# A change to a kernel

A Trainium2 kernel in Tile. Each change is traced through the code before it is run; then its result is given, and at the end why.

## The inputs

From the reference program:

~~~python
D_MODEL = 1024
BATCH = 1
SEQ = 2048
DEPTH = 1
DEC_BATCH = 8
DEC_SEQ = 8
PAST_LEN = 16384
PAGE_SIZE = 128
MIX_W = D_MODEL
CONV_W = MIX_W // 2
RWKV_W = MIX_W - CONV_W
HEAD_DIM = 64
N_HEADS_RWKV = RWKV_W // HEAD_DIM
N_CONV_GROUPS = CONV_W // HEAD_DIM
CONV_K = 3
DECAY_LORA = 64
A_LORA = 64
CONV_COLS = 4 * CONV_W
RWKV_COLS = 4 * RWKV_W + DECAY_LORA + A_LORA
IN_COLS = CONV_COLS + RWKV_COLS
RMS_EPS = 1e-6
GN_EPS = 64e-5
DECAY_SCALE = math.exp(-0.5)
kernel_name = "hybrid_shortconv_rwkv7_decode_step"
_first_inputs = setup_inputs
_narrow_inputs = setup_inputs
_drawn_inputs = setup_inputs
def setup_inputs(seed: int = 0) -> dict:
    key = jax.random.key(seed)
    ks = jax.random.split(key, 24)
    f = jnp.float32
    nrm = lambda i, shape, s: jax.random.normal(ks[i], shape, f) * s
    return {
        "x_prompt": nrm(0, (BATCH, SEQ, D_MODEL), 1.0),
        "x_sample": nrm(1, (DEC_BATCH, DEC_SEQ, D_MODEL), 1.0),
        "state_conv": nrm(2, (DEPTH, DEC_BATCH, CONV_K - 1, CONV_W), 1.0),
        "state_shift": nrm(3, (DEPTH, DEC_BATCH, D_MODEL), 1.0),
        "state_wkv": nrm(4, (DEPTH, DEC_BATCH, N_HEADS_RWKV, HEAD_DIM, HEAD_DIM), 0.5),
        "norm_g": 1.0 + nrm(5, (DEPTH, D_MODEL), 0.02),
        "w_in": nrm(6, (DEPTH, D_MODEL, IN_COLS), D_MODEL ** -0.5),
        "mu_shift": jax.random.uniform(ks[7], (DEPTH, RWKV_COLS), f, 0.0, 1.0),
        "conv_w": nrm(8, (DEPTH, CONV_K, CONV_W), CONV_K ** -0.5),
        "w_dec2": nrm(9, (DEPTH, DECAY_LORA, RWKV_W), 0.1),
        "w0": nrm(10, (DEPTH, RWKV_W), 0.5) + 1.0,
        "w_a2": nrm(11, (DEPTH, A_LORA, RWKV_W), 0.1),
        "a0": nrm(12, (DEPTH, RWKV_W), 0.1),
        "k_k": 0.85 + nrm(13, (DEPTH, RWKV_W), 0.05),
        "k_a": 1.0 + nrm(14, (DEPTH, RWKV_W), 0.05),
        "r_k": nrm(15, (DEPTH, N_HEADS_RWKV, HEAD_DIM), 0.1),
        "lnx_g": 1.0 + nrm(16, (DEPTH, RWKV_W), 0.02),
        "lnx_b": nrm(17, (DEPTH, RWKV_W), 0.02),
        "w_out": nrm(18, (DEPTH, MIX_W, D_MODEL), MIX_W ** -0.5),
        "final_norm_g": 1.0 + nrm(19, (D_MODEL,), 0.02),
    }
def setup_inputs(seed=0):
    import zlib
    import numpy as np
    out = dict(_first_inputs(seed))
    spreads = {}
    factors = {}
    for name, (base, spread) in spreads.items():
        noise = np.random.default_rng([zlib.crc32(name.encode()), seed]).standard_normal(out[name].shape)
        drawn = base * np.exp(spread * noise) if base else spread * noise
        out[name] = __import__('jax').numpy.asarray(drawn.astype(out[name].dtype))
    for name, factor in factors.items():
        out[name] = (out[name] * factor).astype(out[name].dtype)
    return out
def setup_inputs(seed=0):
    out = dict(_narrow_inputs(seed))
    wider = {'k_k': 6.25, 'lnx_g': 10.43, 'lnx_b': 11.02, 'final_norm_g': 3.19}
    for name, times in wider.items():
        mean = out[name].mean()
        out[name] = (mean + times * (out[name] - mean)).astype(out[name].dtype)
    return out
def setup_inputs(seed=0):
    import zlib
    import numpy as np
    out = dict(_drawn_inputs(seed))
    spreads = {}
    factors = {}
    for name, (base, spread) in spreads.items():
        noise = np.random.default_rng([zlib.crc32(name.encode()), seed]).standard_normal(out[name].shape)
        drawn = base * np.exp(spread * noise) if base else spread * noise
        out[name] = __import__('jax').numpy.asarray(drawn.astype(out[name].dtype))
    for name, factor in factors.items():
        out[name] = (out[name] * factor).astype(out[name].dtype)
    return out
~~~

## The kernel

This version passes the check below.

~~~python
import math
from contextlib import ExitStack
import concourse.bass as bass
import concourse.tile as tile
from concourse import mybir
from concourse._compat import with_exitstack
F32 = mybir.dt.float32
F32R = mybir.dt.float32r
BF16 = mybir.dt.bfloat16
I32 = mybir.dt.int32
AF = mybir.ActivationFunctionType
ALU = mybir.AluOpType
PSUM = bass.MemoryType.PSUM
DRAM = bass.MemoryType.DRAM
D = 1024
CW = 512
HD = 64
KT = D // 128
SEQ = 2048
NB, NS = 8, 8
SAMP = NB * NS
NPAIR = 4
CH = 64
HALF = SEQ // 2
CONV_COLS = 4 * CW
DS = math.exp(-0.5)
RMS_EPS = 1e-6
GN_EPS = 64e-5
MAGIC = float(0x5F3759DF)
TW = 388
C_ID, C_MASK, C_SMASK, C_BONES, C_HSEL, C_SCM, C_SCS, C_BM = 0, 128, 256, 384, 512, 514, 898, 962
NCONST = 970
P_MU, P_KK, P_KA, P_RK, P_LG, P_LB, P_W0, P_A0, P_CW = 0, 17, 21, 25, 29, 33, 37, 41, 45
NPRM = 57
def constants():
    import numpy as np
    c = np.zeros((128, NCONST), np.float32)
    p = np.arange(128)
    s = p % 64
    t = np.arange(64)
    c[:, C_ID:C_ID + 128] = p[:, None] == p[None, :]
    strict = (s[:, None] < t[None, :])
    incl = (s[:, None] <= t[None, :])
    same = (s[:, None] // 8 == t[None, :] // 8)
    c[:, C_MASK:C_MASK + 64] = strict
    c[:, C_MASK + 64:C_MASK + 128] = incl
    c[:, C_SMASK:C_SMASK + 64] = strict & same
    c[:, C_SMASK + 64:C_SMASK + 128] = incl & same
    c[:, C_BONES:C_BONES + 128] = (p[:, None] // 64) == (p[None, :] // 64)
    c[:, C_HSEL] = p < 64
    c[:, C_HSEL + 1] = p >= 64
    c[:, C_SCM:C_SCM + 384] = (np.arange(384) % 64 != 0)[None, :]
    c[:, C_SCS:C_SCS + 64] = (t % 8 != 0)[None, :]
    c[:, C_BM:C_BM + 8] = (s[:, None] // 8) == np.arange(8)[None, :]
    return c
class Blk:
    def __init__(self, i, cols, c0, np_, p0, samp, base):
        self.i, self.cols, self.c0, self.np, self.p0, self.samp = i, cols, c0, np_, p0, samp
        self.o = base + p0
        self.t0 = 0 if samp else self.o
        self.nt = np_ + (SAMP if samp else 0)
        self.ch0 = p0 // CH
        self.nch = np_ // CH
def half_blocks(hf):
    if hf == 0:
        return [Blk(0, 330, 74, 256, 0, True, SAMP), Blk(1, 384, 0, 384, 256, False, SAMP),
                Blk(2, 384, 0, 384, 640, False, SAMP)]
    return [Blk(0, 256, 0, 256, 0, False, 0), Blk(1, 384, 0, 384, 256, False, 0),
            Blk(2, 384, 0, 384, 640, False, 0)]
@with_exitstack
def trunk_kernel(ctx, tc, I, O):
    nc = tc.nc
    act, dve, pe, pool, sync = nc.scalar, nc.vector, nc.tensor, nc.gpsimd, nc.sync
    pools = {}
    for nm in ("const", "xn", "w", "half", "pair", "tmp", "small", "ch"):
        pools[nm] = ctx.enter_context(tc.tile_pool(name=nm, bufs=1))
    psum = ctx.enter_context(tc.tile_pool(name="psum", bufs=1, space=PSUM))
    dram = ctx.enter_context(tc.tile_pool(name="dram", bufs=1, space=DRAM))
    cnt = [0]
    def T(pool, shape, tag, bufs=1, dt=F32):
        cnt[0] += 1
        return pools[pool].tile(shape, dt, tag=tag, bufs=bufs, name=f"{tag}_{cnt[0]}")
    def PS(shape, tag, bufs):
        cnt[0] += 1
        return psum.tile(shape, F32, tag=tag, bufs=bufs, name=f"{tag}_{cnt[0]}")
    def AX(shape):
        return PS(shape, "ax", 2)
    def CX(shape):
        return PS(shape, "cx", 1)
    def tmp():
        return T("tmp", [128, TW], "t", 7)
    def copy(out, in_, scale=1.0, bias=0.0):
        act.activation(out=out, in_=in_, func=AF.Copy, scale=scale, bias=bias)
    def stt(out, in0, scalar, in1, op0=ALU.mult, op1=ALU.mult):
        dve.scalar_tensor_tensor(out=out, in0=in0, scalar=scalar, in1=in1, op0=op0, op1=op1)
    def tt(out, in0, in1, op):
        dve.tensor_tensor(out=out, in0=in0, in1=in1, op=op)
    def mul(out, in0, in1):
        tt(out, in0, in1, ALU.mult)
    def mm(out, lhsT, rhs, start=True, stop=True):
        pe.matmul(out, lhsT=lhsT, rhs=rhs, start=start, stop=stop)
    yd = [[dram.tile([D, bl.nt], F32, name=f"yd{hf}{bl.i}") for bl in half_blocks(hf)] for hf in range(2)]
    cst = T("const", [128, NCONST], "cst")
    sync.dma_start(out=cst, in_=I["consts"])
    ident = cst[:, C_ID:C_ID + 128]
    bones = cst[:, C_BONES:C_BONES + 128]
    hsel = cst[:, C_HSEL:C_HSEL + 2]
    bmask = cst[:, C_BM:C_BM + 8]
    def rowtile():
        return T("half", [128, HALF + SAMP], "la", 1)[:, :D]
    prow = T("ch", [128, 9 * 64], "c2", 4)[:NPRM, :128]
    for col, nm, n in ((P_MU, "mu_shift", 17), (P_KK, "k_k", 4), (P_KA, "k_a", 4), (P_LG, "lnx_g", 4),
                       (P_LB, "lnx_b", 4), (P_W0, "w0", 4), (P_A0, "a0", 4)):
        act.dma_start(out=prow[col:col + n, :], in_=I[nm].rearrange("a (t p) -> (a t) p", p=128))
    act.dma_start(out=prow[P_RK:P_RK + 4, :], in_=I["r_k"].rearrange("a (t h) d -> (a t) (h d)", h=2))
    act.dma_start(out=prow[P_CW:P_CW + 12, :], in_=I["conv_w"].rearrange("a c (t p) -> (a c t) p", p=128))
    wda = T("const", [128, CW], "wda")
    act.dma_start(out=wda[0:64, :], in_=I["w_dec2"].rearrange("a k c -> (a k) c"))
    act.dma_start(out=wda[64:128, :], in_=I["w_a2"].rearrange("a k c -> (a k) c"))
    scr = T("ch", [128, 9 * 64], "c2", 4)[:16, :CW]
    act.dma_start(out=scr, in_=I["state_conv"].rearrange("a b k c -> (a b k) c"))
    prm = T("const", [128, NPRM], "prm")
    pp = AX([128, NPRM])
    pe.transpose(out=pp, in_=prow, identity=ident[:NPRM, :NPRM])
    copy(prm, pp)
    stc = T("const", [128, 4, 16], "stc")
    pp = AX([128, 4, 16])
    for g in range(4):
        pe.transpose(out=pp[:, g, :], in_=scr[:, g * 128:(g + 1) * 128], identity=ident[:16, :16])
    copy(stc, pp)
    def pcol(base, i):
        return prm[:, base + i:base + i + 1]
    omm = T("const", [128, 17], "omm")
    dve.tensor_scalar(out=omm, in0=prm[:, P_MU:P_MU + 17], scalar1=-1.0, scalar2=1.0, op0=ALU.mult, op1=ALU.add)
    nkk = T("const", [128, 4], "nkk")
    dve.tensor_scalar(out=nkk, in0=prm[:, P_KK:P_KK + 4], scalar1=-1.0, scalar2=None, op0=ALU.mult)
    hwa = T("const", [128, 8], "hwa")
    dve.tensor_scalar(out=hwa, in0=prm[:, P_W0:P_W0 + 8], scalar1=0.5, scalar2=None, op0=ALU.mult)
    hka = T("const", [128, 4], "hka")
    dve.tensor_scalar(out=hka, in0=prm[:, P_KA:P_KA + 4], scalar1=0.5, scalar2=None, op0=ALU.mult)
    c0 = T("const", [128, 4], "c0")
    dve.tensor_scalar(out=c0, in0=hka, scalar1=-1.0, scalar2=1.0, op0=ALU.mult, op1=ALU.add)
    carry = T("const", [128, 17], "carry")
    ucarry = T("const", [128, 4, 2], "ucarry")
    pool.memset(ucarry, 0.0)
    sst = []
    for p in range(NPAIR):
        t = T("const", [128, 64], f"sst{p}")
        pool.memset(t, 0.0)
        sst.append(t)
    def rsqrt(x, n, rows=128, tag="x"):
        w = 9 if tag == "g" else 1
        y = T("small", [128, w], "nwy" + tag, 2)[:rows, :n]
        a = T("small", [128, w], "nwa" + tag, 2)[:rows, :n]
        dve.tensor_scalar(out=a.bitcast(I32), in0=x.bitcast(I32), scalar1=1, scalar2=None,
                          op0=ALU.logical_shift_right)
        dve.tensor_scalar(out=y.bitcast(I32), in0=a.bitcast(I32), scalar1=-1.0, scalar2=MAGIC,
                          op0=ALU.mult, op1=ALU.add)
        for _ in range(3):
            mul(a, y, y)
            stt(a, a, -0.5, x)
            stt(y, a, 1.5, y, ALU.add, ALU.mult)
        return y
    def norm_rows(src, rows, grow):
        xt = T("half", [128, 1108], "hp", 4)[:, :D][:rows]
        sync.dma_start(out=xt, in_=src)
        junk = T("w", [128, D], "wr", 2, BF16)[:rows]
        ss = T("small", [128, 1], "ss", 2)[:rows]
        act.activation(out=junk, in_=xt, func=AF.Square, accum_out=ss)
        dve.tensor_scalar(out=ss, in0=ss, scalar1=1.0 / D, scalar2=RMS_EPS, op0=ALU.mult, op1=ALU.add)
        r = rsqrt(ss, 1, rows)
        stt(xt, xt, r, grow[:rows])
        return xt
    def split(hi, lo, src, eng=dve):
        copy(hi, src)
        eng.tensor_tensor(out=lo, in0=src, in1=hi.bitcast(F32), op=ALU.subtract)
    def xprep(hf):
        grow = rowtile()
        sync.dma_start(out=grow, in_=I["norm_g"].partition_broadcast(128).rearrange("p a d -> p (a d)"))
        xh, xl = [], []
        for bl in half_blocks(hf):
            h = T("xn", [128, KT, bl.cols], f"xh{bl.i}", 1, F32R)
            l = T("xn", [128, KT, bl.cols], f"xl{bl.i}", 1, F32R)
            xh.append(h)
            xl.append(l)
            if bl.samp:
                pool.memset(h[:, :, 72:74].bitcast(F32), 0.0)
                pool.memset(l[:, :, 72:74].bitcast(F32), 0.0)
                sr = T("half", [128, 1108], "hp", 4)[:, :D][:NB]
                sync.dma_start(out=sr, in_=I["state_shift"].rearrange("a b d -> (a b) d"))
                ps = AX([128, KT, NB])
                for k in range(KT):
                    pe.transpose(out=ps[:, k, :], in_=sr[:, k * 128:(k + 1) * 128], identity=ident[:NB, :NB])
                hv = h[:, :, 0:72].rearrange("p k (b j) -> p k b j", j=9)
                lv = l[:, :, 0:72].rearrange("p k (b j) -> p k b j", j=9)
                split(hv[:, :, :, 0], lv[:, :, :, 0], ps)
                xt = norm_rows(I["x_sample"].rearrange("b t d -> (b t) d"), SAMP, grow)
                for b in range(NB):
                    act.dma_start(out=O["shift_s"][0, b:b + 1, :], in_=xt[b * 8 + 7:b * 8 + 8, :])
                ps = AX([128, KT, SAMP])
                for k in range(KT):
                    pe.transpose(out=ps[:, k, :], in_=xt[:, k * 128:(k + 1) * 128], identity=ident[:SAMP, :SAMP])
                for k in range(KT):
                    split(hv[:, k, :, 1:9], lv[:, k, :, 1:9], ps[:, k, :].rearrange("p (b j) -> p b j", j=8))
            for i in range(bl.np // 128):
                tok = hf * HALF + bl.p0 + i * 128
                xt = norm_rows(I["x_prompt"][0, tok:tok + 128, :], 128, grow)
                if tok + 128 == SEQ:
                    act.dma_start(out=O["shift_p"][0], in_=xt[127:128, :])
                o = bl.c0 + i * 128
                for q in range(2):
                    ps = AX([128, 4, 128])
                    for k in range(4):
                        kk = q * 4 + k
                        pe.transpose(out=ps[:, k, :], in_=xt[:, kk * 128:(kk + 1) * 128], identity=ident)
                    split(h[:, q * 4:q * 4 + 4, o:o + 128], l[:, q * 4:q * 4 + 4, o:o + 128], ps)
        return xh, xl
    def load_w(src):
        wh = T("w", [128, KT, 128], "wh", 2, F32R)
        wl = T("w", [128, KT, 128], "wl", 2, F32R)
        for q in range(2):
            wr = T("w", [128, 4, 128], "wr", 2)
            sync.dma_start(out=wr, in_=src[q * 512:(q + 1) * 512, :].rearrange("(k p) c -> p k c", p=128))
            split(wh[:, q * 4:q * 4 + 4, :], wl[:, q * 4:q * 4 + 4, :], wr, pool)
        return wh, wl
    def project(xs, hf, *tiles):
        ws = [load_w(I["w_in"][0, :, col:col + 128]) for col, _ in tiles]
        for bl in half_blocks(hf):
            for (wh, wl), (_, evac) in zip(ws, tiles):
                xh, xl = xs[0][bl.i], xs[1][bl.i]
                ps = PS([128, bl.cols], "pj", 2)
                for k in range(KT):
                    mm(ps, wh[:, k, :], xh[:, k, :], start=(k == 0), stop=False)
                    mm(ps, wh[:, k, :], xl[:, k, :], start=False, stop=False)
                    mm(ps, wl[:, k, :], xh[:, k, :], start=False, stop=(k == KT - 1))
                evac(bl, ps)
                yield
    def s9(ap):
        return ap[:, 0:72].rearrange("p (b j) -> p b j", j=9)
    def s8(ap):
        return ap[:, 0:64].rearrange("p (b j) -> p b j", j=8)
    def conv_group(xs, hf, g):
        sp = 80 if hf == 0 else 0
        u = T("half", [128, 1108], "hp", 4)
        z = T("half", [128, 1108], "hp", 4)
        us = u[:, 0:80].rearrange("p (b j) -> p b j", j=10)
        up = u[:, sp:sp + 2 + HALF]
        def ev_h(bl, ps):
            if bl.samp:
                copy(us[:, :, 2:10], s9(ps)[:, :, 1:9])
                copy(us[:, :, 0:2], stc[:, g, :].rearrange("p (b j) -> p b j", j=2))
            if bl.i == 0:
                copy(up[:, 0:2], ucarry[:, g, :])
            copy(up[:, 2 + bl.p0:2 + bl.p0 + bl.np], ps[:, bl.c0:bl.cols])
        def ev_c(bl, ps):
            if bl.samp:
                mul(us[:, :, 2:10], us[:, :, 2:10], s9(ps)[:, :, 1:9])
                for b in range(1):
                    zs = s8(z)
                    copy(zs, us[:, :, 0:8], scale=pcol(P_CW, g))
                    stt(zs, us[:, :, 1:9], pcol(P_CW, 4 + g), zs, ALU.mult, ALU.add)
                    stt(zs, us[:, :, 2:10], pcol(P_CW, 8 + g), zs, ALU.mult, ALU.add)
                cs = T("small", [128, 8, 2], "csv")
                copy(cs, us[:, :, 8:10])
                pt = AX([16, 128])
                pe.transpose(out=pt, in_=cs.rearrange("p b j -> p (b j)"), identity=ident)
                ct = tmp()[:16, :128]
                copy(ct, pt)
                act.dma_start(out=O["conv_s"].rearrange("a b k c -> (a b k) c")[:, g * 128:(g + 1) * 128], in_=ct)
            a, n = bl.p0, bl.np
            cur = up[:, 2 + a:2 + a + n]
            mul(cur, cur, ps[:, bl.c0:bl.cols])
            zp = z[:, bl.o:bl.o + n]
            copy(zp, up[:, a:a + n], scale=pcol(P_CW, g))
            stt(zp, up[:, a + 1:a + 1 + n], pcol(P_CW, 4 + g), zp, ALU.mult, ALU.add)
            stt(zp, cur, pcol(P_CW, 8 + g), zp, ALU.mult, ALU.add)
            if bl.i == 2:
                copy(ucarry[:, g, :], up[:, HALF:HALF + 2])
                if hf == 1:
                    pt = AX([2, 128])
                    pe.transpose(out=pt, in_=ucarry[:, g, :], identity=ident)
                    ct = tmp()[:16, :128][:2]
                    copy(ct, pt)
                    act.dma_start(out=O["conv_p"][0, 0, :, g * 128:(g + 1) * 128], in_=ct)
        def each(bl, fn):
            if bl.samp:
                fn(s8(z), lambda ps: s9(ps)[:, :, 1:9], lambda t: s8(t))
            fn(z[:, bl.o:bl.o + bl.np], lambda ps: ps[:, bl.c0:bl.cols], lambda t: t[:, 0:bl.np])
        def ev_b(bl, ps):
            each(bl, lambda zz, f, _: mul(zz, zz, f(ps)))
        def ev_g(bl, ps):
            def one(zz, f, ft):
                t = ft(tmp())
                act.activation(out=t, in_=f(ps), func=AF.Tanh, scale=0.5)
                stt(t, t, 1.0, f(ps), ALU.add, ALU.mult)
                mul(zz, zz, t)
            each(bl, one)
            sync.dma_start(out=yd[hf][bl.i][g * 128:(g + 1) * 128, :], in_=z[:, bl.t0:bl.t0 + bl.nt])
        yield from project(xs, hf, (g * 128, ev_h))
        yield from project(xs, hf, (2 * CW + g * 128, ev_c))
        yield from project(xs, hf, (CW + g * 128, ev_b))
        yield from project(xs, hf, (3 * CW + g * 128, ev_g))
    def shifter(hf, i, dst):
        state = {}
        def ev(bl, ps):
            mb = state.pop("mb", None)
            if mb is None:
                mb = tmp()
                if hf == 1:
                    copy(mb[:, 0:1], carry[:, i:i + 1])
            n = bl.cols
            copy(mb[:, 1:1 + n], ps, scale=pcol(P_MU, i))
            if bl.i < 2:
                nx = tmp()
                state["mb"] = nx
                copy(nx[:, 0:1], ps[:, n - 1:n], scale=pcol(P_MU, i))
            elif hf == 0:
                copy(carry[:, i:i + 1], mb[:, n:n + 1])
            om = omm[:, i:i + 1]
            out, after = dst(bl)
            if bl.samp:
                stt(s8(out), s9(ps)[:, :, 1:9], om, s9(mb[:, 1:])[:, :, 0:8], ALU.mult, ALU.add)
            po = SAMP if bl.samp else 0
            stt(out[:, po:po + bl.np], ps[:, bl.c0:n], om, mb[:, bl.c0:n], ALU.mult, ALU.add)
            if after is not None:
                after()
        return ev
    class Pair:
        def __init__(self, hf, p):
            self.hf, self.p = hf, p
    def heads():
        return ((0, slice(0, 64)), (1, slice(64, 128)))
    def rwkv_pair(S, xs, la):
        hf, p = S.hf, S.p
        S.stored = lambda bl: store_blocks(S, bl)
        samp = hf == 0
        S.cb = 1 if samp else 0
        cb = S.cb
        k = T("half", [128, 1108], "hp", 4)
        rr = T("half", [128, 1108], "hp", 4)
        W = T("half", [128, 1112], "hp3", 1)
        S.bls = half_blocks(hf)
        def btiles(tag, per, shape=None):
            return [T("pair", [128, per * mx], f"{tag}{i}", 1) if shape is None else
                    T("pair", [128, mx] + shape, f"{tag}{i}", 1) for i, mx in enumerate((5, 6, 6))]
        S.v, S.sg, S.bv = (btiles(t, 64) for t in ("v", "sg", "bv"))
        S.L = [btiles(f"L{h}", 0, [128]) for h in range(2)]
        S.AB = btiles("AB", 0, [128])
        S.bk = btiles("bk", 0, [2, 64])
        S.Q = T("small", [128, 17], "Q", 2)
        S.wc = T("small", [128, 16], "wc", 2)
        S.wcs = T("small", [128, 8], "wcs", 2) if samp else None
        Wp = W[:, 72 * cb:72 * cb + 16 * 65].rearrange("p (c j) -> p c j", j=65)
        Ws = W[:, 0:72].rearrange("p (b j) -> p b j", j=9)
        pool.memset(Wp[:, :, 0:1], 1.0)
        if samp:
            pool.memset(Ws[:, :, 0:1], 1.0)
        def parts(bl):
            r = []
            e = 0
            if bl.samp:
                r.append((0, SAMP, slice(0, 1), Ws, 8))
                e = 1
            r.append((bl.o, bl.np, slice(e, e + bl.nch), Wp[:, bl.ch0:bl.ch0 + bl.nch, :], 64))
            return r
        def after_k(bl):
            t0, nt = bl.t0, bl.nt
            pd, pa = AX([128, nt]), AX([128, nt])
            cs = slice(p * 128, (p + 1) * 128)
            mm(pd, wda[0:64, cs], la[0:64, t0:t0 + nt])
            mm(pa, wda[64:128, cs], la[64:128, t0:t0 + nt])
            td, ta, cum, wi, cc, sq = tmp(), tmp(), tmp(), tmp(), tmp(), tmp()
            kb = k[:, t0:t0 + nt]
            act.activation(out=td[:, :nt], in_=pd, func=AF.Tanh, scale=0.5, bias=hwa[:, p:p + 1])
            copy(td[:, :nt], td[:, :nt], scale=0.5, bias=0.5)
            act.activation(out=ta[:, :nt], in_=pa, func=AF.Tanh, scale=0.5, bias=hwa[:, 4 + p:5 + p])
            act.activation(out=cc[:, :nt], in_=ta[:, :nt], func=AF.Identity, scale=hka[:, p:p + 1],
                           bias=c0[:, p:p + 1])
            copy(ta[:, :nt], ta[:, :nt], scale=0.5, bias=0.5)
            for o, n, chs, Wv, j in parts(bl):
                a = o - t0
                m = cst[:, C_SCS:C_SCS + n] if j == 8 else cst[:, C_SCM:C_SCM + n]
                dve.tensor_tensor_scan(out=cum[:, a:a + n], data0=m, data1=td[:, a:a + n], initial=0.0,
                                       op0=ALU.mult, op1=ALU.add)
                act.activation(out=Wv[:, :, 1:j + 1], in_=cum[:, a:a + n].rearrange("p (c j) -> p c j", j=j),
                               func=AF.Exp, scale=-DS)
                if j == 8:
                    copy(S.wcs, Wv[:, :, j])
                else:
                    copy(S.wc[:, bl.ch0:bl.ch0 + bl.nch], Wv[:, :, j])
            act.activation(out=wi[:, :nt], in_=cum[:, :nt], func=AF.Exp, scale=DS)
            act.activation(out=sq[:, :nt], in_=kb, func=AF.Square, scale=pcol(P_KK, p))
            pq = AX([128, 4, 2])
            for j in range(bl.nch // 2):
                a = (SAMP if bl.samp else 0) + j * 128
                mm(pq[:, j, :], sq[:, a:a + 128], hsel)
            if bl.samp:
                mm(pq[0:64, 3, :], sq[:, 0:64], hsel)
            h2 = bl.nch // 2
            for h, hs in heads():
                for par in range(2):
                    qv = S.Q[hs, cb + bl.ch0:cb + bl.ch0 + bl.nch].rearrange("p (c r) -> p c r", r=2)[:, :, par]
                    dve.tensor_scalar(out=qv, in0=pq[par * 64:par * 64 + 64, 0:h2, h], scalar1=1e-24, scalar2=None,
                                      op0=ALU.max)
                if bl.samp:
                    dve.tensor_scalar(out=S.Q[hs, 0:1], in0=pq[0:64, 3, h:h + 1], scalar1=1e-24, scalar2=None,
                                      op0=ALU.max)
            qa = (0 if bl.samp else cb + bl.ch0)
            qb = cb + bl.ch0 + bl.nch
            dve.reciprocal(out=S.Q[:, qa:qb], in_=S.Q[:, qa:qb])
            stt(ta[:, :nt], kb, pcol(P_KK, p), ta[:, :nt])
            for o, n, chs, Wv, j in parts(bl):
                a = o - t0
                lo = S.L[0][bl.i][:, chs, 0:64]
                if j == 8:
                    lo = lo.rearrange("p c (b j) -> p (c b) j", j=8)
                stt(lo, k[:, o:o + n].rearrange("p (c j) -> p c j", j=j), nkk[:, p:p + 1], Wv[:, :, 0:j])
                for h, hs in heads():
                    mul(S.bk[bl.i][hs, chs, h, :], ta[hs, a:a + n].rearrange("p (c j) -> p c j", j=64),
                        wi[hs, a:a + n].rearrange("p (c j) -> p c j", j=64))
            mul(kb, kb, cc[:, :nt])
            for o, n, chs, Wv, j in parts(bl):
                a = o - t0
                for h, hs in heads():
                    mul(S.bk[bl.i][hs, chs, 1 - h, :], k[hs, o:o + n].rearrange("p (c j) -> p c j", j=64),
                        wi[hs, a:a + n].rearrange("p (c j) -> p c j", j=64))
        def amat(bl, ca, n, smask=False):
            c0_ = C_SMASK if smask else C_MASK
            L, AB, bk = [S.L[h][bl.i] for h in range(2)], S.AB[bl.i], S.bk[bl.i]
            for h, hs in heads():
                pa = AX([128, n, 128])
                for i in range(n):
                    mm(pa[:, i, :], bk[hs, ca + i].rearrange("p a t -> p (a t)"), L[h][hs, ca + i, :])
                os_ = slice(64, 128) if h == 0 else slice(0, 64)
                for rows, dst in ((hs, AB), (os_, L[h])):
                    m = cst[rows, c0_:c0_ + 128].unsqueeze(1).to_broadcast([64, n, 128])
                    mul(dst[rows, ca:ca + n, :], pa[rows], m)
            ab = AB[:, ca:ca + n, 0:64]
            q0 = ca if bl.samp else cb + bl.ch0 + ca
            mul(ab, ab, S.Q[:, q0:q0 + n].unsqueeze(2).to_broadcast([128, n, 64]))
        def after_r(bl):
            t0, nt = bl.t0, bl.nt
            for o, n, chs, Wv, j in parts(bl):
                lo = S.L[0][bl.i][:, chs, 64:128]
                if j == 8:
                    lo = lo.rearrange("p c (b j) -> p (c b) j", j=8)
                mul(lo, rr[:, o:o + n].rearrange("p (c j) -> p c j", j=j), Wv[:, :, 1:j + 1])
                copy(S.L[1][bl.i][64:128, chs, :], S.L[0][bl.i][64:128, chs, :])
            rb = rr[:, t0:t0 + nt]
            stt(rb, rb, pcol(P_RK, p), k[:, t0:t0 + nt])
            e = 0
            if bl.samp:
                amat(bl, 0, 1, True)
                e = 1
            if bl.nch == 4:
                amat(bl, e, 4)
            else:
                amat(bl, 0, 3)
                amat(bl, 3, 3)
            S.stored(bl)
        def after_v(bl):
            t0, nt = bl.t0, bl.nt
            pb = AX([128, nt])
            mm(pb, bones, rr[:, t0:t0 + nt])
            mul(S.bv[bl.i][:, :nt], pb, S.v[bl.i][:, :nt])
        def after_g(bl, g):
            nt = bl.nt
            t = tmp()
            act.activation(out=t[:, :nt], in_=g[:, :nt], func=AF.Tanh, scale=0.5)
            stt(S.sg[bl.i][:, :nt], t[:, :nt], 1.0, g[:, :nt], ALU.add, ALU.mult)
        def to(tile_, after=None):
            return lambda bl: (tile_[:, bl.t0:bl.t0 + bl.nt], (lambda: after(bl)) if after else None)
        def to_tmp(after):
            def f(bl):
                t = tmp()
                return t, lambda: after(bl, t)
            return f
        yield from project(xs, hf, (CONV_COLS + CW + p * 128, shifter(hf, 4 + p, to(k))))
        yield from project(xs, hf, (CONV_COLS + p * 128, shifter(hf, p, to(rr))))
        vg = project(xs, hf, (CONV_COLS + 2 * CW + p * 128, shifter(hf, 8 + p, lambda bl: (S.v[bl.i], None))),
                     (CONV_COLS + 3 * CW + 128 + p * 128, shifter(hf, 13 + p, to_tmp(after_g))))
        bls = half_blocks(hf)
        next(vg)
        next(vg)
        for bl in bls:
            if bl.i < 2:
                next(vg)
                next(vg)
            after_k(bl)
            after_r(bl)
            after_v(bl)
            yield
        yield from vg
    def subst(na, x, n, par):
        rows = na.shape[0]
        cw = x.shape[1]
        for s in range(n - 1):
            w = min(s // par + 1, cw)
            m = n - 1 - s
            t = T("small", [128, 144], "sub", 1)[:rows, :w * m].rearrange("p (c t) -> p c t", t=m)
            mul(t, x[:, 0:w, s:s + 1].to_broadcast([rows, w, m]),
                na[:, s, s + 1:n].unsqueeze(1).to_broadcast([rows, w, m]))
            tt(x[:, 0:w, s + 1:n], x[:, 0:w, s + 1:n], t, ALU.add)
            if s % 4 == 3:
                yield
    def store_blocks(S, bl):
        if bl.i == 0:
            cnt[0] += 1
            S.dn = dram.tile([2, 2, 16, 32, 32], F32, tag="dn", bufs=2, name=f"dn_{cnt[0]}")
        e = 1 if bl.samp else 0
        for h in range(2):
            for b in range(2):
                r = h * 64 + b * 32
                sync.dma_start(out=S.dn[h, b, bl.ch0:bl.ch0 + bl.nch].rearrange("c s t -> s c t"),
                               in_=S.AB[bl.i][r:r + 32, e:e + bl.nch, b * 32:b * 32 + 32])
    def inverse(S):
        cb = S.cb
        na = T("pair", [128, 32, 32], "na", 1)
        x = T("pair", [128, 16, 32], "xi", 1)
        pool.memset(x, 0.0)
        xf = x.rearrange("p c t -> p (c t)")
        for q in range(2):
            pool.memset(xf[q * 64:q * 64 + 64, q::34], 1.0)
        for q in range(2):
            sync.dma_start(out=na[q * 64:q * 64 + 64], in_=S.dn.rearrange("h b c s t -> (h b c) s t"))
        if cb:
            ab = S.AB[0][:, 0, 0:64]
            dd = T("small", [128, 8], "dd", 1)
            dve.tensor_reduce(out=dd, in_=ab.rearrange("p (b t) -> p t b", t=8), axis=mybir.AxisListType.X, op=ALU.add)
            nas = T("small", [16, 8, 8], "nas", 1)
            sync.dma_start(out=nas, in_=dd)
            xs_ = T("small", [16, 8, 8], "xis", 1)
            pool.memset(xs_, 0.0)
            pool.memset(xs_.rearrange("p c t -> p (c t)")[:, 0::9], 1.0)
            yield from subst(nas, xs_, 8, 1)
            d2 = T("small", [128, 8], "d2", 1)
            sync.dma_start(out=d2, in_=xs_)
            mul(ab.rearrange("p (b t) -> p b t", t=8), d2.unsqueeze(1).to_broadcast([128, 8, 8]),
                bmask.unsqueeze(2).to_broadcast([128, 8, 8]))
        yield from subst(na, x, 32, 2)
        yield
        cnt[0] += 1
        dx = dram.tile([2, 2, 16, 16, 2, 32], F32, tag="dx", bufs=2, name=f"dx_{cnt[0]}")
        for q in range(2):
            sync.dma_start(out=dx[:, :, :, :, q, :].rearrange("h b c s t -> (h b c) s t"), in_=x[q * 64:q * 64 + 64])
        ty = T("pair", [128, 2, 16, 32], "na", 1)
        t1, ys = ty[:, 0], ty[:, 1]
        for bl in S.bls:
            AB, n, c0_ = S.AB[bl.i], bl.nch, bl.ch0
            e = 1 if bl.samp else 0
            for h in range(2):
                for b in range(2):
                    r = h * 64 + b * 32
                    sync.dma_start(out=AB[r:r + 32, e:e + n, b * 32:b * 32 + 32],
                                   in_=dx[h, b, c0_:c0_ + n].rearrange("c s q t -> (s q) c t"))
            dve.transpose(out=t1[:, c0_:c0_ + n, :], in_=AB[:, e:e + n, 0:32])
            py = CX([128, n, 32])
            for c in range(n):
                for h in range(2):
                    a, b = h * 64, h * 64 + 32
                    mm(py[b:b + 32, c, :], AB[a:a + 32, e + c, 32:64], t1[a:a + 32, c0_ + c, :])
            copy(ys[32:64, c0_:c0_ + n], py[32:64])
            dve.tensor_copy(out=ys[96:128, c0_:c0_ + n], in_=py[96:128])
            pt = CX([128, n, 32])
            for c in range(n):
                for h in range(2):
                    a, b = h * 64, h * 64 + 32
                    mm(pt[a:a + 32, c, :], ys[b:b + 32, c0_ + c, :], AB[b:b + 32, e + c, 32:64])
            copy(AB[0:32, e:e + n, 32:64], pt[0:32])
            dve.tensor_copy(out=AB[64:96, e:e + n, 32:64], in_=pt[64:96])
    def group_tiles(S, bi, ca, n):
        bt = T("ch", [128, 4, 128], "bt", 2)
        sv = T("ch", [128, 4, 2, 64], "sv", 2)
        pb = CX([128, 4, 128])
        for i in range(n):
            pe.transpose(out=pb[:, i, :], in_=S.bk[bi][:, ca + i].rearrange("p a t -> p (a t)"), identity=ident)
        copy(bt[:, 0:n, :], pb[:, 0:n, :])
        o = ca * 64
        if n == 1:
            pv = CX([64, 128])
            pe.transpose(out=pv, in_=S.v[bi][:, o:o + 64], identity=ident)
            copy(sv[64:128, 0, 0, :], pv[:, 0:64])
            copy(sv[0:64, 0, 1, :], pv[:, 64:128])
        else:
            m = n // 2
            pv = CX([128, m, 128])
            for i in range(m):
                pe.transpose(out=pv[:, i, :], in_=S.v[bi][:, o + i * 128:o + i * 128 + 128], identity=ident)
            svv = sv.rearrange("p (i r) h v -> p i r h v", r=2)
            for par in range(2):
                rows = slice(par * 64, par * 64 + 64)
                copy(svv[64:128, 0:m, par, 0, :], pv[rows, :, 0:64])
                copy(svv[0:64, 0:m, par, 1, :], pv[rows, :, 64:128])
        return bt, sv
    def chain_banks():
        return PS([128, 4, 64], "ca", 1), PS([128, 2, 64], "cb", 1)
    def wkv(S):
        hf, p, cb = S.hf, S.p, S.cb
        def chunk(bi, c, q, wc, bt, sv, i, po, nxt, pc, sample=None):
            L, AB = [S.L[h][bi] for h in range(2)], S.AB[bi]
            px, pu, pm = pc[0][:, 2 * (i % 2)], pc[0][:, 2 * (i % 2) + 1], pc[1][:, i % 2]
            for h, hs in heads():
                mm(px[hs], L[h][:, c, 0:64], sv[:, i, h, :])
            for h, hs in heads():
                mm(po[hs], L[h][:, c, 64:128], sv[:, i, h, :], start=True, stop=False)
            xs_ = T("ch", [128, 64], "xs", 2)
            if sample is None:
                dve.tensor_copy(out=xs_, in_=px)
                tS = T("ch", [128, 64], "tS", 2)
                for h, hs in heads():
                    copy(tS[hs], sv[hs, i, h, :], scale=S.wc[hs, wc:wc + 1])
            else:
                tt(xs_, px, sample, ALU.add)
            for h, hs in heads():
                mm(pu[hs], AB[hs, c, 0:64], xs_[hs])
            for h, hs in heads():
                dve.tensor_scalar(out=sv[hs, i, h, :], in0=pu[hs], scalar1=S.Q[hs, q:q + 1], scalar2=None,
                                  op0=ALU.mult)
            if sample is None:
                for h, hs in heads():
                    mm(pm[hs], bt[:, i, hs], sv[:, i, h, :])
                for h, hs in heads():
                    stt(nxt(h)[hs], pm[hs], S.wc[hs, wc:wc + 1], tS[hs], ALU.mult, ALU.add)
            for h, hs in heads():
                mm(po[hs], AB[hs, c, 64:128], sv[hs, i, h, :], start=False, stop=True)
        groups = []
        for bl in S.bls:
            e = 1 if bl.samp else 0
            for g in range(0, bl.nch, 4):
                groups.append((bl, e + g, min(4, bl.nch - g)))
        ob = T("ch", [128, 6, 64], "c2", 4)
        if cb:
            sample_chunk(S, chunk, ob)
        bt, sv = group_tiles(S, 0, groups[0][1], groups[0][2])
        for h, hs in heads():
            pool.tensor_copy(out=sv[hs, 0, h, :], in_=sst[p][hs])
        po = None
        for gi, (bl, ca, n) in enumerate(groups):
            e = 1 if bl.samp else 0
            if ca == e:
                po = PS([128, bl.nch, 64], "oo", 1)
                if bl.i:
                    ob = T("ch", [128, 6, 64], "c2", 4)
            nbt, nsv = bt, sv
            pc = chain_banks()
            for i in range(n):
                if i == n - 1:
                    if gi == len(groups) - 1:
                        nxt = lambda h: sst[p]
                    else:
                        g = groups[gi + 1]
                        nbt, nsv = group_tiles(S, g[0].i, g[1], g[2])
                        nxt = lambda h, t=nsv: t[:, 0, h, :]
                else:
                    nxt = lambda h, t=sv, j=i + 1: t[:, j, h, :]
                c = ca + i - e
                chunk(bl.i, ca + i, cb + bl.ch0 + c, bl.ch0 + c, bt, sv, i, po[:, c], nxt, pc)
            bt, sv = nbt, nsv
            if ca - e + n == bl.nch:
                copy(ob[:, e:e + bl.nch, :], po)
                gn_out(S, ob, bl)
        if hf == 1:
            sp = T("ch", [128, 9, 64], "c2", 4)[:, :2]
            for h, hs in heads():
                copy(sp[hs, h, :], sst[p][hs])
                pool.memset(sp[hs, 1 - h, :], 0.0)
            pt = CX([128, 128])
            pe.transpose(out=pt, in_=sp.rearrange("p a v -> p (a v)"), identity=ident)
            so = T("ch", [128, 64], "tS", 2)
            for h, hs in heads():
                copy(so[hs], pt[hs, hs])
            sync.dma_start(out=O["wkv_p"][0, 0, 2 * p:2 * p + 2].rearrange("h v j -> (h v) j"), in_=so)
    def sample_chunk(S, chunk, ob):
        p = S.p
        sn = T("ch", [128, 9, 64], "c2", 4)[:, :8]
        for h, hs in heads():
            act.dma_start(out=sn[hs], in_=I["state_wkv"][0, :, 2 * p + h].rearrange("b v j -> v b j"))
        s0 = T("ch", [128, 9, 64], "c2", 4)[:, :8]
        for q in range(2):
            pt = CX([64, 4, 128])
            for b in range(4):
                pe.transpose(out=pt[:, b, :], in_=sn[:, q * 4 + b, :], identity=ident)
            for h, hs in heads():
                copy(s0[hs, q * 4:q * 4 + 4, :], pt[:, :, hs])
        bt, sv = group_tiles(S, 0, 0, 1)
        pool.memset(sv[0:64, 0, 0, :], 0.0)
        pool.memset(sv[64:128, 0, 1, :], 0.0)
        pp_ = CX([128, 8, 2, 8])
        for b in range(8):
            for h, hs in heads():
                mm(pp_[hs, b], s0[hs, b, :], S.L[h][0][hs, 0, :].rearrange("p (a t) -> p a t", a=2)[:, :, b * 8:b * 8 + 8])
        pts = T("ch", [128, 2, 64], "pts", 1)
        for a in range(2):
            copy(pts[:, a, :].rearrange("p (b j) -> p b j", j=8), pp_[:, :, a, :])
        pt = CX([128, 128])
        pe.transpose(out=pt, in_=pts.rearrange("p a t -> p (a t)"), identity=ident)
        xo = T("ch", [128, 2, 64], "xo", 1)
        for a in range(2):
            for h, hs in heads():
                copy(xo[hs, a, :], pt[a * 64:a * 64 + 64, hs])
        po = PS([128, 1, 64], "oo", 1)
        chunk(0, 0, 0, None, bt, sv, 0, po[:, 0], None, chain_banks(), sample=xo[:, 0, :])
        tt(ob[:, 0, :], po[:, 0], xo[:, 1, :], ALU.add)
        zm = T("ch", [128, 9, 64], "c2", 4)[:, :8]
        pm = CX([128, 8, 64])
        for h, hs in heads():
            mul(zm, sv[:, 0, h, :].unsqueeze(1).to_broadcast([128, 8, 64]),
                bmask.unsqueeze(2).to_broadcast([128, 8, 64]))
            mm(pm[hs], bt[:, 0, hs], zm)
            if h == 0:
                zm = T("ch", [128, 9, 64], "c2", 4)[:, :8]
        tt(s0, pm, s0, ALU.add)
        mul(s0, s0, S.wcs.unsqueeze(2).to_broadcast([128, 8, 64]))
        pt = CX([128, 4, 128])
        for i in range(4):
            pe.transpose(out=pt[:, i, :], in_=s0[:, 2 * i:2 * i + 2, :].rearrange("p b v -> p (b v)"), identity=ident)
        so = T("ch", [128, 9 * 64], "c2", 4)[:, :512].rearrange("p (a b) -> p a b", a=4)
        copy(so, pt)
        for b2 in range(2):
            for h in range(2):
                sync.dma_start(
                    out=O["wkv_s"][0].rearrange("(i r) h v j -> r h v i j", r=2)[b2, 2 * p + h],
                    in_=so[b2 * 64:b2 * 64 + 64, :, h * 64:h * 64 + 64])
    def gn_out(S, ob, bl):
        e = 1 if bl.samp else 0
        n = bl.nch + e
        BV, SG = S.bv[bl.i], S.sg[bl.i]
        p = S.p
        st = T("small", [128, 9, 6], "st", 1)[:, :n]
        for i in range(n):
            dve.bn_stats(out=st[:, i, :], in_=ob[:, i, :])
        a = T("small", [128, 9], "ga", 1)[:, :n]
        m = T("small", [128, 9], "gm", 1)[:, :n]
        v = T("small", [128, 9], "gv", 1)[:, :n]
        tt(a, st[:, :, 1], st[:, :, 4], ALU.subtract)
        mul(a, a, a)
        tt(m, st[:, :, 1], st[:, :, 4], ALU.add)
        dve.tensor_scalar(out=m, in0=m, scalar1=0.5, scalar2=None, op0=ALU.mult)
        tt(v, st[:, :, 2], st[:, :, 5], ALU.add)
        stt(v, a, 16.0, v, ALU.mult, ALU.add)
        dve.tensor_scalar(out=v, in0=v, scalar1=1.0 / 64, scalar2=GN_EPS, op0=ALU.mult, op1=ALU.add)
        r = rsqrt(v, n, 128, "g")
        for i in range(n):
            dve.tensor_scalar(out=ob[:, i, :], in0=ob[:, i, :], scalar1=m[:, i:i + 1], scalar2=r[:, i:i + 1],
                              op0=ALU.subtract, op1=ALU.mult)
        yo = T("ch", [128, 9 * 64], "c2", 4)[:, :n * 64]
        m2 = bl.nch // 2
        pt = CX([128, m2, 128])
        for i in range(m2):
            pe.transpose(out=pt[:, i, :], in_=ob[:, e + 2 * i:e + 2 * i + 2, :].rearrange("p c v -> p (c v)"),
                         identity=ident)
        yv = yo[:, e * 64:].rearrange("p (i r t) -> p i r t", r=2, t=64)
        bvv = BV[:, e * 64:n * 64].rearrange("p (i r t) -> p i r t", r=2, t=64)
        for h, hs in heads():
            for par in range(2):
                stt(yv[hs, :, par, :], pt[par * 64:par * 64 + 64, :, hs], pcol(P_LG, p)[hs], bvv[hs, :, par, :],
                    ALU.mult, ALU.add)
        if e:
            pt = CX([64, 128])
            pe.transpose(out=pt, in_=ob[:, 0, :], identity=ident)
            for h, hs in heads():
                stt(yo[hs, 0:64], pt[:, hs], pcol(P_LG, p)[hs], BV[hs, 0:64], ALU.mult, ALU.add)
        stt(yo, yo, pcol(P_LB, p), SG[:, :n * 64], ALU.add, ALU.mult)
        sync.dma_start(out=yd[S.hf][bl.i][CW + p * 128:CW + (p + 1) * 128, :], in_=yo)
    def out_weights():
        woh, wol = [], []
        for i, (a, n) in enumerate(((0, 2), (2, 3), (5, 3))):
            h = T("xn", [128, n, D], f"xh{i}", 1, F32R)
            l = T("xn", [128, n, D], f"xl{i}", 1, F32R)
            for k in range(n):
                kk = a + k
                wr = T("half", [128, 1108], "hp", 4)[:, :D]
                sync.dma_start(out=wr, in_=I["w_out"][0, kk * 128:(kk + 1) * 128, :])
                split(h[:, k, :], l[:, k, :], wr, pool if k % 2 else dve)
                woh.append(h[:, k, :])
                wol.append(l[:, k, :])
        return woh, wol
    def out_tile(woh, wol, frow, ysrc, rows, xsrc, dst):
        yr = T("half", [128, 1112], "hp3", 1)[:, :D].rearrange("p (k t) -> p k t", k=KT)[:, :, :rows]
        sync.dma_start(out=yr, in_=ysrc.rearrange("(k p) t -> p k t", p=128))
        yh = T("w", [128, KT, 128], "wh", 2, F32R)[:, :, :rows]
        yl = T("w", [128, KT, 128], "wl", 2, F32R)[:, :, :rows]
        copy(yh, yr, scale=0.5)
        stt(yl, yr, 0.5, yh.bitcast(F32), ALU.mult, ALU.subtract)
        xt = T("half", [128, 1108], "hp", 4)[:, :D][:rows]
        sync.dma_start(out=xt, in_=xsrc)
        ss = T("small", [128, 2], "ss2", 2)[:rows]
        junk = T("w", [128, D], "wr", 2, BF16)[:rows]
        for q in range(2):
            ps = PS([128, 512], "pj", 2)[:rows]
            cs = slice(q * 512, (q + 1) * 512)
            for k in range(KT):
                mm(ps, yh[:, k, :], woh[k][:, cs], start=(k == 0), stop=False)
                mm(ps, yh[:, k, :], wol[k][:, cs], start=False, stop=False)
                mm(ps, yl[:, k, :], woh[k][:, cs], start=False, stop=(k == KT - 1))
            tt(xt[:, cs], ps, xt[:, cs], ALU.add)
            act.activation(out=junk[:, cs], in_=xt[:, cs], func=AF.Square, accum_out=ss[:, q:q + 1])
        s = T("small", [128, 1], "ss", 2)[:rows]
        tt(s, ss[:, 0:1], ss[:, 1:2], ALU.add)
        dve.tensor_scalar(out=s, in0=s, scalar1=1.0 / D, scalar2=RMS_EPS, op0=ALU.mult, op1=ALU.add)
        r = rsqrt(s, 1, rows)
        stt(xt, xt, r, frow[:rows])
        act.dma_start(out=dst, in_=xt)
    def run(gen):
        for _ in gen:
            pass
    xs = xprep(0)
    for s in range(8):
        hf, p = divmod(s, NPAIR)
        if p == 0:
            la = T("half", [128, HALF + SAMP], "la", 1)
            def after_la(bl):
                act.activation(out=la[0:64, bl.t0:bl.t0 + bl.nt], in_=la[0:64, bl.t0:bl.t0 + bl.nt], func=AF.Tanh)
            run(project(xs, hf, (CONV_COLS + 3 * CW,
                                 shifter(hf, 12, lambda bl: (la[:, bl.t0:bl.t0 + bl.nt], lambda: after_la(bl))))))
        S = Pair(hf, p)
        run(rwkv_pair(S, xs, la))
        if s == 3:
            run(conv_group(xs, hf, p))
            xs = xprep(1)
        run(inverse(S))
        wkv(S)
        if s != 3:
            run(conv_group(xs, hf, p))
    woh, wol = out_weights()
    frow = rowtile()
    sync.dma_start(out=frow, in_=I["final_norm_g"].partition_broadcast(128))
    xp = I["x_prompt"][0]
    for hf in range(2):
        for bl in half_blocks(hf):
            e = SAMP if bl.samp else 0
            for i in range(bl.np // 128):
                t = slice(hf * HALF + bl.p0 + i * 128, hf * HALF + bl.p0 + (i + 1) * 128)
                out_tile(woh, wol, frow, yd[hf][bl.i][:, e + i * 128:e + (i + 1) * 128], 128, xp[t, :], O["y_p"][0, t, :])
            if bl.samp:
                out_tile(woh, wol, frow, yd[hf][bl.i][:, 0:SAMP], SAMP, I["x_sample"].rearrange("b t d -> (b t) d"),
                         O["y_s"].rearrange("b t d -> (b t) d"))
_INS = ["x_prompt", "x_sample", "state_conv", "state_shift", "state_wkv", "norm_g", "w_in", "mu_shift", "conv_w",
        "w_dec2", "w0", "w_a2", "a0", "k_k", "k_a", "r_k", "lnx_g", "lnx_b", "w_out", "final_norm_g"]
_OUTS = [("y_p", (1, SEQ, D)), ("y_s", (NB, NS, D)), ("conv_p", (1, 1, 2, CW)), ("shift_p", (1, 1, D)),
         ("wkv_p", (1, 1, 8, HD, HD)), ("conv_s", (1, NB, 2, CW)), ("shift_s", (1, NB, D)),
         ("wkv_s", (1, NB, 8, HD, HD))]
def kernel(**inputs):
    import numpy as np
    import concourse.bacc as bacc
    from concourse.bass_utils import run_bass_kernel_spmd
    nc = bacc.Bacc("TRN2", target_bir_lowering=False, num_devices=1)
    arrays, I, O = {}, {}, {}
    named = [(n, np.ascontiguousarray(inputs[n])) for n in _INS] + [("consts", constants())]
    for name, a in named:
        arrays[f"in_{name}"] = a
        I[name] = nc.dram_tensor(f"in_{name}", a.shape, mybir.dt.from_np(a.dtype), kind="ExternalInput").ap()
    for name, shape in _OUTS:
        O[name] = nc.dram_tensor(f"out_{name}", shape, F32, kind="ExternalOutput").ap()
    with tile.TileContext(nc) as tc:
        trunk_kernel(tc, I, O)
    r = run_bass_kernel_spmd(nc, [arrays], core_ids=[0])
    return tuple(r.results[0][f"out_{name}"] for name, _ in _OUTS)
~~~

## The check

Each version is built for the chip and then run in the instruction-level simulator with its race detector on. The run must end, and the outputs must be finite and agree with the reference within bounds. A version can fail by a data race, a semaphore race, a deadlock, NaN or inf, wrong values, a read of memory that it has not written, or a refusal by the build. The simulator fills memory that was never written with NaN and refuses most reads of bytes that still belong to an earlier tile. Tile gives a tile its slot at its first write; tiles of one tag take their slots in the order in which the code first writes them, while other ready work may be reordered; a deadlock over slots is found when the kernel is built.

## Change 1, to the kernel above

~~~diff
--- before.py
+++ after.py
@@ -149,17 +149,8 @@
         pool.memset(t, 0.0)
         sst.append(t)
     def rsqrt(x, n, rows=128, tag="x"):
-        w = 9 if tag == "g" else 1
-        y = T("small", [128, w], "nwy" + tag, 2)[:rows, :n]
-        a = T("small", [128, w], "nwa" + tag, 2)[:rows, :n]
-        dve.tensor_scalar(out=a.bitcast(I32), in0=x.bitcast(I32), scalar1=1, scalar2=None,
-                          op0=ALU.logical_shift_right)
-        dve.tensor_scalar(out=y.bitcast(I32), in0=a.bitcast(I32), scalar1=-1.0, scalar2=MAGIC,
-                          op0=ALU.mult, op1=ALU.add)
-        for _ in range(3):
-            mul(a, y, y)
-            stt(a, a, -0.5, x)
-            stt(y, a, 1.5, y, ALU.add, ALU.mult)
+        y = T("small", [128, 9 if tag == "g" else 1], "nwy" + tag, 2)[:rows, :n]
+        pool.tensor_scalar(out=y, in0=x, scalar1=-0.5, scalar2=None, op0=ALU.pow)
         return y
     def norm_rows(src, rows, grow):
         xt = T("half", [128, 1108], "hp", 4)[:, :D][:rows]
@@ -605,6 +596,9 @@
                 mm(po[hs], L[h][:, c, 64:128], sv[:, i, h, :], start=True, stop=False)
             xs_ = T("ch", [128, 64], "xs", 2)
             if sample is None:
+                for h, hs in heads():
+                    vs = slice(64, 128) if h == 0 else slice(0, 64)
+                    mm(pm[hs], bt[vs, i, hs], sv[vs, i, h, :], start=True, stop=False)
                 dve.tensor_copy(out=xs_, in_=px)
                 tS = T("ch", [128, 64], "tS", 2)
                 for h, hs in heads():
@@ -613,16 +607,21 @@
                 tt(xs_, px, sample, ALU.add)
             for h, hs in heads():
                 mm(pu[hs], AB[hs, c, 0:64], xs_[hs])
-            for h, hs in heads():
-                dve.tensor_scalar(out=sv[hs, i, h, :], in0=pu[hs], scalar1=S.Q[hs, q:q + 1], scalar2=None,
-                                  op0=ALU.mult)
             if sample is None:
+                u = T("ch", [128, 64], "u", 2)
+                dve.tensor_scalar(out=u, in0=pu, scalar1=S.Q[:, q:q + 1], scalar2=None, op0=ALU.mult)
                 for h, hs in heads():
-                    mm(pm[hs], bt[:, i, hs], sv[:, i, h, :])
+                    mm(pm[hs], bt[hs, i, hs], u[hs], start=False, stop=True)
                 for h, hs in heads():
                     stt(nxt(h)[hs], pm[hs], S.wc[hs, wc:wc + 1], tS[hs], ALU.mult, ALU.add)
-            for h, hs in heads():
-                mm(po[hs], AB[hs, c, 64:128], sv[hs, i, h, :], start=False, stop=True)
+                us = (u, u)
+            else:
+                us = (sv[:, i, 0, :], sv[:, i, 1, :])
+                for h, hs in heads():
+                    dve.tensor_scalar(out=us[h][hs], in0=pu[hs], scalar1=S.Q[hs, q:q + 1], scalar2=None,
+                                      op0=ALU.mult)
+            for h, hs in heads():
+                mm(po[hs], AB[hs, c, 64:128], us[h][hs], start=False, stop=True)
         groups = []
         for bl in S.bls:
             e = 1 if bl.samp else 0
~~~

### Trace

1. The hunks in order.
 - `rsqrt`: tag `nwa…` goes; `y` keeps tag `nwy…`; seventeen-odd DVE ops become one `pool.tensor_scalar(... op0=ALU.pow)`.
 - `chunk`, prompt branch: two new matmuls into `pm` (tag `cb`, one bank) with `start=True, stop=False`, reading `bt[vs]` and `sv[vs]`.
 - `chunk`, middle: the write of `pu*Q` into `sv` leaves the prompt branch; new tile `u` ([128,64], pool `ch`, bufs 2); the closing `pm` matmul uses `bt[hs, i, hs]` and `u[hs]`.
 - `chunk`, end: the sample branch keeps the write into `sv`; `po` closes from `us[h][hs]`.

2. `rsqrt` operands. Does GpSimd meet PSUM? Callers pass `ss`, `s` and `v`, all `T("small", ...)`, hence SBUF; `y` is SBUF too. The Trainium skill bars GpSimd from PSUM only. Each `x` is a mean square or variance plus an epsilon (`RMS_EPS`, `GN_EPS`), so positive, and the power -0.5 is finite. The Trainium skill does not list ALU operations per engine, so legality of `pow` on this engine is not proved by any line; it stays a small residual risk.

3. `rsqrt` readers. `r` is used as a pointer scalar on DVE with `[:rows]`, and in `gn_out` as `r[:, i:i+1]` for `i < n`, with `n` at most 6 (block 0 with sample: 4+1=5). The Pool op writes exactly `[:rows, :n]`. DVE writes x, Pool reads x, DVE reads y: cross-engine edges on tracked tiles. The old code read `x` through bit casts; nobody now reads `a`. Closed.

4. Algebra of the split product. Old: `mm(pm[hs], bt[:, i, hs], sv[:, i, h, :])`, K=128. In `bk` for channels `hs`, slot `h` holds the `ta*wi` part and slot `1-h` the `k*wi` part; after the transpose, rows `h*64..` are the former. `sv[hs,i,h]` held u and the other half v. For h=0 the new first matmul takes rows 64:128, where `group_tiles` writes `svv[64:128, ..., 0, :]`, that is v; for h=1 rows 0:64, written by `svv[0:64, ..., 1, :]`. The second takes rows `hs` with `u[hs]`. The sum equals the old K=128 product. Closed.

5. `u` itself. `pu[0:64]` is head 0 and `pu[64:128]` head 1, and `S.Q[hs, ...]` is filled for each head's partitions, so a full-width multiply with `S.Q[:, q:q + 1]` gives what two half-width ones gave. One PSUM tensor input, a pointer scalar and an SBUF output: legal for VectorE.

6. Does anything still want u inside `sv`? In the prompt branch the readers of `sv[hs, i, h]` are px, the po start and `copy(tS[hs], sv[hs, i, h, :], ...)`, all wanting the state. State for i=0 of the first group comes from `pool.tensor_copy(out=sv[hs, 0, h, :], ...)`; for i=1..3 from `nxt(h)` at `t[:, j, h, :]`; at i=n-1 it goes into `nsv[:, 0]`, or `sst[p]` for the last group. The sample branch still writes `us[h][hs]`, which is `sv[hs, i, h]`, and `sample_chunk` multiplies full `sv[:, 0, h, :]` afterwards. Every half is written. Closed.

7. Accumulation bits on `pm`. The group is now open from before pu until after u. Can another `first_mm` land in bank `cb` in between and clear its bits? Only `pm` of other chunks writes this tile, at column `i % 2`. For i=0, start(0) clears the bank in quadrants 0-1 (h=0) and 2-3 (h=1); stop(0) adds into set bits. Start(1) does not depend on the state, since it reads only v and `bt`, so it is ready early. Yet stt(0) reads the same bank of the same tensor on DVE and precedes it in the code; the bank-level dependency makes start(1) wait for stt(0), which waits for stop(0). Same for i=2 and 3. At a group boundary a new `cb` tile with bufs 1 waits for the old one's last stt. Clearing bits of a finished column leaves its data. Closed.

8. Row tiles. Start for h=0 is row tile 64 into partitions 0:64, stop for h=0 is row tile 0 into the same bank and quadrants. The Trainium skill's PSUM page warns that two TensorE writes from different row tiles into one bank × quadrant collide. Can start(i) and stop(i) overlap? Stop needs u, u needs pu, and pu's matmuls are in the code after start. If the scheduler placed pu before start, start and stop could become neighbours. px and po start precede start in the code and all its inputs are ready when theirs are; pu must wait for DVE's `xs_` copy of px. So start is available well before pu, and PE's matmuls complete in order. An adjacency would require start to be held behind pu; what holds it is stt(i-1), and px(i) needs that very stt. In a new group `bt`, v and the released bank are also in hand by then. Closed on that ordering.
 Stop(i) against start(i+1): separated by stt(i), step 7. The start pair itself goes (64,0) then (0,64): different quadrants of the bank.

9. `po`. Start uses K=128, stop uses rows `hs` from `u[hs]`; `AB[hs]` and `u[hs]` share a start partition. Stop(i) comes in the code before start(i+1) of the same `oo` tile, so queue order keeps the groups apart. Start(i+1) also needs the new state. Moving `pm` ahead does not touch this bank. Closed.

10. Slots of `u`. Two slots; u(i+2) waits for the readers of u(i), pm stop(i) and po stop(i), neither of which waits for anything later. No cycle. `tS` and `xs` keep their order. In the sample chunk `pc[1]` is never written, so it takes no slot, while `u` is not created there at all. No PSUM tag is added: ax 2, cx 1, pj 2, ca, cb, oo make 8 banks.

11. SBUF space, per partition in bytes, rounded up to 32.
 const 3904+2048+256+256+96+128+96+32+1024 = 7840.
 xn 2×(10560+12288+12288) = 70272.
 w 8192+8192+4096 = 20480.
 half 4352+4×4448+4448 = 26592.
 pair 13056+17408+8704+8704+4096+2048 = 54016.
 tmp 7×1568 = 10976.
 small after losing `nwax` (64) and `nwag` (128): 2336.
 ch 9216+4096+4096+512+512+512+512 = 19456, plus `u` 512 = 19968.
 Sum 212480 against about 212,800: about 300 bytes left; before it was 212160. It fits, though tightly; a few small constants held outside the pools would still fit.

12. Weighing. No certain fault appears. Numerically the product is the same sum and `pow` is at least as exact as three Newton steps. The riskiest new access is `mm(pm[hs], bt[vs, i, hs], sv[vs, i, h, :], start=True, stop=False)`, closed by the earlier chunk's `stt(nxt(h)[hs], pm[hs], ...)` on the same bank and by the px to `xs_` to pu to u chain. Residual risks are a build refusal over `pow` on Pool or the narrow space margin. The forecast is a pass.

Verdict before the run: it passes the check (chance of passing: 79 in 100).

### Result

The version was refused by the build.

~~~text
AssertionError: tensor_scalar on nc.gpsimd: op0=pow and op1=bypass must each be one of bypass, add, subtract, mult, max, min, is_equal, is_gt, is_ge, is_le, is_lt, the Pool engine's TENSOR_SCALAR op set (neuron-cc: NCC_IXCG966 "Instruction engine check failed (Pool)"; a bit-vector op pair is a Vector-engine-only form there, NCC_IBIR766). not_equal and the bit-vector ops run on nc.vector.tensor_scalar; divide, pow, mod and abs_max on neither engine's tensor_scalar
  line 806, in trunk_kernel: xs = xprep(0)
  line 188, in xprep: xt = norm_rows(I["x_sample"].rearrange("b t d -> (b t) d"), SAMP, grow)
  line 162, in norm_rows: r = rsqrt(ss, 1, rows)
  line 153, in rsqrt: pool.tensor_scalar(out=y, in0=x, scalar1=-0.5, scalar2=None, op0=ALU.pow)
~~~

## Trying a fix

Steps 2 and 12 leave the legality of `pow` on Pool open; the message settles it. At line 153 `rsqrt` issues `pool.tensor_scalar(... op0=ALU.pow)`, and `pow` is outside the printed Pool set. The first `norm_rows` call, line 188 in `xprep(0)`, reaches it. Moving the line to DVE would not help, since the message rules out `pow` on either engine's `tensor_scalar`. The repair needs an inverse square root from permitted operations. Pool has `mult` and `add`, which suffice for Newton steps, but its set has no shift for the seed. The two seed operations therefore return to DVE, and the iteration stays on Pool as the change intended. Every caller shares this helper; no other printed line uses `pow`.

~~~diff
--- before.py
+++ after.py
@@ -150,6 +150,16 @@
         sst.append(t)
     def rsqrt(x, n, rows=128, tag="x"):
-        y = T("small", [128, 9 if tag == "g" else 1], "nwy" + tag, 2)[:rows, :n]
-        pool.tensor_scalar(out=y, in0=x, scalar1=-0.5, scalar2=None, op0=ALU.pow)
+        w = 9 if tag == "g" else 1
+        y = T("small", [128, w], "nwy" + tag, 2)[:rows, :n]
+        a = T("small", [128, w], "nwa" + tag, 1)[:rows, :n]
+        dve.tensor_scalar(out=a.bitcast(I32), in0=x.bitcast(I32), scalar1=1, scalar2=None,
+                          op0=ALU.logical_shift_right)
+        dve.tensor_scalar(out=y.bitcast(I32), in0=a.bitcast(I32), scalar1=-1.0, scalar2=MAGIC,
+                          op0=ALU.mult, op1=ALU.add)
+        for _ in range(3):
+            pool.tensor_tensor(out=a, in0=y, in1=y, op=ALU.mult)
+            pool.tensor_tensor(out=a, in0=a, in1=x, op=ALU.mult)
+            pool.tensor_scalar(out=a, in0=a, scalar1=-0.5, scalar2=1.5, op0=ALU.mult, op1=ALU.add)
+            pool.tensor_tensor(out=y, in0=y, in1=a, op=ALU.mult)
         return y
     def norm_rows(src, rows, grow):
~~~

The seed operations are those of the passing kernel, and Pool now receives only `mult` and `add` on SBUF tiles. Three Newton steps keep the former accuracy apart from rounding. One slot per `nwa` tag costs 32 + 64 bytes, so step 11's total becomes 212576 of about 212,800. The risks are that margin and a second fault in the split `pm` accumulation, which this refusal kept from running. Steps 4, 7 and 8 support that accumulation, so a pass is likelier. Chance of passing: 83 in 100.

The patched version passed the check.

The patched version passed, so the refusal is cured for the check; it was not run on a chip. No run tested the Pool iteration or the split `pm` product alone. The single Pool operation is given up: `rsqrt` now issues two on DVE and twelve on Pool, and `nwa` returns. The message bars only the shift from Pool; the second seed operation uses `mult` and `add`, which are in Pool's set, but no run tried it there on int32 views.

## Why change 1 failed

An instruction must use an operation that its engine accepts in that exact form; the message states this rule for `tensor_scalar` on Pool. The refusal comes while the instruction is traced, so shapes, values and schedule play no part, and the edits in `chunk` are not reached. Before the change, `rsqrt` kept to DVE operations that build: a shift, then multiplies and adds.

On a chip. The build refuses this version, so no program exists and nothing reaches a chip.

The trace in hindsight. Step 2 went wrong. It raised the right question, then left it: "legality of `pow` on this engine is not proved by any line; it stays a small residual risk". It checked memory and positive inputs only. The printed evidence was the call itself: an operation that no other line of the kernel uses, in a form and on an engine where the kernel had never used it. The only other Pool arithmetic is the subtract in `split`, a `tensor_tensor`. Step 12 then ranked that open point below an access already closed, and its "No certain fault appears" is false: the `pow` call is refused in every build.

Step 1 also miscounts: the old `rsqrt` had 2 + 3×3 = 11 DVE operations, not "seventeen-odd".

The sum in step 11 recounts correctly to 212480; the returned `nwa` tags, with one slot each, add 96 bytes, giving 212576, and the patched version builds. It keeps the split `pm` matmuls of steps 7 and 8, and the checker raised nothing on them.

To carry over. When a change gives an engine an ALU operation the kernel has not used there in that instruction form, check that operation against the set allowed for that engine and form: `pow` was refused in Pool's `tensor_scalar`, and the message rules it out in DVE's too, while `mult` and `add` were accepted on Pool. An unproved legality of an operation that every build must meet should weigh heavily in the forecast.
